# A change to a kernel

A Trainium2 kernel in raw Bass. Each change is traced through the code before it is run; then its result is given, and at the end why.

## The inputs

From the reference program:

~~~python
D_MODEL = 1024
BATCH = 1
SEQ = 256
DEPTH = 2
N_MIXERS = 2
N_RWKV_LAYERS = (DEPTH + 1) // 2
N_GMLP_LAYERS = DEPTH // 2
N_MEM = 256
RWKV_HEAD = 64
RWKV_HEADS = D_MODEL // RWKV_HEAD
LORA_DECAY = 64
LORA_AAA = 64
LORA_GATE = 160
GN_EPS = 64e-5
GMLP_CHUNK = 128
GMLP_WIDTH = 2 * D_MODEL
GMLP_GROUP_DIM = 128
GMLP_GROUPS = GMLP_WIDTH // GMLP_GROUP_DIM
XATTN_HEADS = 4
XATTN_HEAD_DIM = D_MODEL // XATTN_HEADS
D_FF = 2816
RMS_EPS = 1e-6
N_A_LAYERS = DEPTH // 2
N_B_LAYERS = DEPTH - N_A_LAYERS
A_HEADS = 8
A_KEY_DIM = 128
A_VAL_DIM = D_MODEL // A_HEADS
A_FORGET_DIM = A_HEADS * A_KEY_DIM
A_VAL_WIDTH = A_HEADS * A_VAL_DIM
A_IN_WIDTH = 2 * A_FORGET_DIM + 2 * A_VAL_WIDTH
A_CHUNK = 64
B_WINDOWS = (128, 512, 2048)
B_DILATIONS = (1, 4, 16)
B_GROUPS = 3
B_HEADS = 16
B_HEAD_DIM = D_MODEL // B_HEADS
B_QKV_WIDTH = B_GROUPS * B_HEADS * B_HEAD_DIM
B_BLOCK = 128
NUM_BUCKETS = 32
MAX_DISTANCE = 2048
EPS = 1e-6
_drawn_inputs = setup_inputs
def setup_inputs(seed=0):
    out = dict(first_inputs(seed))
    for name, value in second_inputs(seed + 1).items():
        if name != "x":
            out[name + "_2"] = value
    return out
def setup_inputs(seed=0):
    import zlib
    import numpy as np
    out = dict(_drawn_inputs(seed))
    spreads = {}
    factors = {'mem_norm': 4.624,
     'xattn_norm': 7.285,
     'rwkv_w1': 3.633,
     'rwkv_w2': 3.595,
     'rwkv_k_k': 2.846,
     'rwkv_ln_b': 6.795,
     'gmlp_v_norm': 5.664,
     'k_gain_2': 4.108,
     'b_q_gain_2': 3.857}
    for name, (base, spread) in spreads.items():
        noise = np.random.default_rng([zlib.crc32(name.encode()), seed]).standard_normal(out[name].shape)
        drawn = base * np.exp(spread * noise) if base else spread * noise
        out[name] = __import__('jax').numpy.asarray(drawn.astype(out[name].dtype))
    for name, factor in factors.items():
        out[name] = (out[name] * factor).astype(out[name].dtype)
    return out
~~~

## The kernel

This version passes the check below. Parts that the changes do not touch are left out, as marked.

~~~python
from contextlib import ExitStack
import math
import numpy as np
import concourse.bass as bass
from concourse import mybir
F32 = mybir.dt.float32
F32R = mybir.dt.float32r
I32 = mybir.dt.int32
ALU = mybir.AluOpType
ACT = mybir.ActivationFunctionType
AX = mybir.AxisListType
P = 128
T = 256
D = 1024
NC = D // P
F = 2816
FC = F // P
RING = 4
WIDE = FC // 2
EPS = 1e-6
KB = 1024
class Steps:
    def __init__(self, sem, counts):
        self.sem, self.counts, self.n = sem, counts, 0
    def done(self, ins, label):
        ins.then_inc(self.sem, 1)
        self.n += 1
        self.counts[label] = self.n
    def wait(self, eng, label):
        eng.wait_ge(self.sem, self.counts.get(label, 1))
class Stage:
    def __init__(self, name, tiles, per_tile, width):
        self.name, self.tiles, self.per_tile, self.width = name, tiles, per_tile, width
        self.slabs = tiles * per_tile
        self.iters = self.slabs // RING
        assert self.slabs % RING == 0
def pack_columns(names_and_widths):
    at, out = 0, {}
# ... lines 39 to 50 left out
COL, N_COLS = pack_columns(VECTORS)
# ... lines 52 to 54 left out
GROUPS = 3
# ... lines 56 to 93 left out
def plan(blocks):
    st = []
    for b in blocks:
        if b.startswith("ffn"):
            st.append(Stage(f"ffn_in{b[3]}", 2 * FC, 1, 8))
            st.append(Stage(f"ffn_out{b[3]}", NC, 2, WIDE))
# ... lines 100 to 117 left out
    for s in st:
        if s.name not in seen:
            seen.add(s.name)
            out.append(s)
    base, row = 0, {8: 0, WIDE: 0}
    for s in out:
        s.base, s.row = base, row[s.width]
# ... lines 125 to 131 left out
GAIN_OF = {"ffn0": "ffn1_norm0", "rwkv": "mix_norm0", "xattn0": "xattn_norm0", "ffn1": "ffn2_norm0",
# ... lines 133 to 136 left out
def run(eng, stage, body, between=None):
    if between:
        assert stage.iters == 2
        body(0, stage.width)
        between()
        body(1, stage.ahead)
        return
    full = stage.iters if stage.ahead == stage.width else stage.iters - 1
    if full > 1:
        with eng.Fori(0, full) as i:
            body(i, stage.width)
    elif full == 1:
        body(0, stage.width)
    if full < stage.iters:
        body(stage.iters - 1, stage.ahead)
def bcast(ap, n):
    return ap.unsqueeze(1).broadcast_to([P, n, ap.shape[-1]])
class Resources:
    def __init__(self, nc, ctx, io, counts):
# ... lines 156 to 158 left out
        def sem(name):
            return ctx.enter_context(nc.semaphore(name))
        self.raw = sb("raw", [P, RING, WIDE * P])
        self.hi = sb("hi", [P, RING, WIDE * P], F32R)
        self.lo = sb("lo", [P, RING, WIDE * P], F32R)
        self.X = sb("X", [P, NC, T])
# ... lines 165 to 172 left out
        self.base = -(-nc.sbuf_base // 64) * 64
        self.room = nc.sbuf_usable_end - self.base
        self.arena = sb("arena", [P, (self.room - 128) // 4])
        self.limit = self.room - 128
        self.Hh = self.at("Hh", 0, [P, NC, T], F32R)
        self.Hl = self.at("Hl", 8 * KB, [P, NC, T], F32R)
        self.memk = self.at("memk", 16 * KB, [P, NC, T])
        self.memv = self.at("memv", 24 * KB, [P, 2, D])
        self.Kh = self.at("Kh", 16 * KB, [P, NC, T], F32R)
        self.Kl = self.at("Kl", 24 * KB, [P, NC, T], F32R)
        self.RKV = self.at("RKV", 84 * KB, [P, T])
        self.gate = self.at("gate", 32 * KB, [P, 2, T])
        self.sgate = self.at("sgate", 34 * KB, [P, 2, T])
        self.up = self.at("up", 36 * KB, [P, 2, T])
        self.act32 = self.at("act32", 38 * KB, [P, 2, T])
# ... lines 188 to 193 stand in the diff
        self.hi_ready = sem("hi_ready")
        self.lo_ready = sem("lo_ready")
        self.slab_used = sem("slab_used")
        self.banks_freed = sem("banks_freed")
        self.h_hi, self.h_lo = sem("h_hi_ready"), sem("h_lo_ready")
        self.kv_hi, self.kv_lo = sem("kv_hi_ready"), sem("kv_lo_ready")
        self.sq_ready, self.sq_added = sem("square_ready"), sem("square_added")
        self.ss_ready, self.std_ready, self.rstd_ready = sem("sumsq_ready"), sem("std_ready"), sem("rstd_ready")
        self.gate_scaled, self.silu_done = sem("gate_scaled"), sem("silu_done")
        self.a_ready, self.ah_ready, self.al_ready = sem("a_ready"), sem("ah_ready"), sem("al_ready")
        self.gelu_done = sem("gelu_done")
        self.proj_act = sem("projection_activated")
        self.loaded = sem("small_loads")
        self.masks_loaded = sem("masks_loaded")
# ... lines 208 to 213 stand in the diff
        self.out_stored = sem("out_stored")
        self.pe_done = Steps(sem("mixer_products"), counts.setdefault("mixer_products", {}))
        self.act_done = Steps(sem("mixer_activations"), counts.setdefault("mixer_activations", {}))
        self.dve_done = Steps(sem("mixer_vectors"), counts.setdefault("mixer_vectors", {}))
        self.pool_done = Steps(sem("mixer_pool"), counts.setdefault("mixer_pool", {}))
        self.loads_before = 0
    def at(self, name, offset, shape, dt=F32):
        size = 4 * int(np.prod(shape[1:]))
        assert offset + size <= self.limit, (name, offset, size, self.limit)
        return self.nc.alloc_sbuf_tensor_at(name, shape, dt, offset=self.base + offset)
    def mask(self, name, n=1):
        i = MASKS.index(name)
# ... lines 226 to 230 left out
class Shared:
# ... lines 232 to 238 left out
    def act_hi(self, act, s, q, width, turn):
# ... lines 240 to 243 left out
        if not (isinstance(s, int) and s < RING):
            act.wait_ge(k.slab_used, s - (RING - 1))
        act.activation(k.hi[:, q, :w], k.raw[:, q, :w], ACT.Copy).then_inc(k.hi_ready, 1)
    def dve_lo(self, dve, s, q, width):
# ... lines 248 to 252 left out
        dve.tensor_tensor(k.lo[:, q, :w], k.raw[:, q, :w], k.hi[:, q, :w].bitcast(F32),
                          ALU.subtract).then_inc(k.lo_ready, 1)
    def sp_stage(self, sp, st):
        k = self.k
        src, w = (k.io["w8"], 8 * P) if st.width == 8 else (k.io["w11"], WIDE * P)
        def body(i, shift):
            for q in range(RING):
                s = st.base + RING * i + q
                if not (isinstance(s, int) and s < RING):
                    sp.wait_ge(k.lo_ready, s - (RING - 1))
                sp.dma_start(k.raw[:, q, :w], src[bass.ds(st.row + shift + RING * i + q, 1), :, :].rearrange(
                    "a p w -> p (a w)")).then_inc(k.landed[q], 16)
        if st.name == "gmlp_uv":
            half = st.iters // 2
            with sp.Fori(0, half) as i:
                body(i, RING * half)
            with sp.Fori(half, st.iters) as i:
                body(i, -RING * half)
            return
        first = 1 if st.base == 0 else 0
        if first:
            body(0, 0)
        if st.iters - first > 1:
            with sp.Fori(first, st.iters) as i:
                body(i, 0)
        elif st.iters > first:
            body(first, 0)
# ... lines 280 to 282 left out
    def pe_slab(self, pe, s, bank, moving, ready=None, chunks=range(NC), first=True, whole=True, spare=3):
        k, q = self.k, s % RING
        pe.wait_ge(k.lo_ready, s + 1)
        pe.wait_ge(k.banks_freed, RING + s + 1 - spare)
        out = bank[:, :T]
        for kc in chunks:
# ... lines 289 to 291 left out
            wh, wl = (w[:, q, kc * P:(kc + 1) * P] for w in (k.hi, k.lo))
            last = kc == NC - 1
            pe.matmul(out, wh, xh, start=first and kc == 0, stop=False)
            pe.matmul(out, wh, xl, start=False, stop=False)
            mm = pe.matmul(out, wl, xh, start=False, stop=last)
        if whole:
            mm.then_inc(k.slab_used, 1)
    def pe_keep_awake(self, pe, n, weights, moving=None):
        still = self.k.mask("identity", 2).rearrange("p a t -> p (a t)")
        for _ in range(n):
            pe.matmul(self.k.bank[5][:, :T], weights, still if moving is None else moving, start=True, stop=True)
    def keys_hi(self, act, c):
        k = self.k
        act.activation(k.Kh[:, c, :], k.X[:, c, :], ACT.Copy, scale=k.v1("kv_norm", c)).then_inc(k.kv_hi, 1)
    def keys_lo(self, dve, c):
        k = self.k
        dve.wait_ge(k.kv_hi, c + 1)
        dve.scalar_tensor_tensor(k.Kl[:, c, :], k.X[:, c, :], k.v1("kv_norm", c), k.Kh[:, c, :].bitcast(F32),
                                 ALU.mult, ALU.subtract).then_inc(k.kv_lo, 1)
    def act_stage(self, act, st, follow=None, between=None, split_first=False):
        k = self.k
        def body(i, ahead):
            for q in range(RING):
                if follow and not split_first:
                    follow(i, q)
                self.act_hi(act, st.base + RING * i + q + RING, q, ahead, st.base // RING + i + 1)
                if follow and split_first:
                    follow(i, q)
        run(act, st, body, between)
    def pe_stage(self, pe, st, moving, ready, between=None, after_first=None, late=False, rest=False, chunks_first=False, pair=False):
        k = self.k
        def first_pair(middle):
            for chunks in (range(st.width - 1), range(st.width - 1, st.width)):
                if chunks.start and middle:
                    middle()
                for q in range(2):
                    s, last = st.base + q, chunks.stop == st.width
                    if not last:
                        pe.wait_ge(k.lo_ready, s + 1)
                        pe.wait_ge(k.banks_freed, s + 1)
                    for kc in chunks:
                        ready(0, kc)
                        xh, xl = moving(0, kc)
                        wh, wl = (w[:, q, kc * P:(kc + 1) * P] for w in (k.hi, k.lo))
                        pe.matmul(k.bank[q][:, :T], wh, xh, start=kc == 0, stop=False)
                        pe.matmul(k.bank[q][:, :T], wh, xl, start=False, stop=False)
                        mm = pe.matmul(k.bank[q][:, :T], wl, xh, start=False, stop=last)
                    if last:
                        mm.then_inc(k.slab_used, 1)
        def body(i, skip=0, parted=False):
            for q in range(skip, RING):
                s, kg = st.base + RING * i + q, q % st.per_tile
                pe.wait_ge(k.lo_ready, s + 1)
                if kg == 0:
                    pe.wait_ge(k.banks_freed, s + 1)
                out = k.bank[q - kg][:, :T]
                for kc in range(st.width):
                    if q < st.per_tile:
                        ready(kg, kc)
                    xh, xl = moving(kg, kc)
                    wh, wl = (w[:, q, kc * P:(kc + 1) * P] for w in (k.hi, k.lo))
                    first, last = kg == kc == 0, kg == st.per_tile - 1 and kc == st.width - 1
                    pe.matmul(out, wh, xh, start=first, stop=False)
                    if parted and q == RING - 1 and kc == 3:
                        for cols in (slice(0, T - 64), slice(T - 64, T)):
                            pe.matmul(out[:, cols], wh, xl[:, cols], start=False, stop=False)
                    else:
                        pe.matmul(out, wh, xl, start=False, stop=False)
                    mm = pe.matmul(out, wl, xh, start=False, stop=last)
                mm.then_inc(k.slab_used, 1)
        def by_chunks():
            for kc in range(st.width):
                ready(0, kc)
                for q in range(RING):
                    if kc == 0:
                        pe.wait_ge(k.lo_ready, st.base + q + 1)
                        pe.wait_ge(k.banks_freed, st.base + q + 1)
                    xh, xl = moving(0, kc)
                    wh, wl = (w[:, q, kc * P:(kc + 1) * P] for w in (k.hi, k.lo))
                    pe.matmul(k.bank[q][:, :T], wh, xh, start=kc == 0, stop=False)
                    pe.matmul(k.bank[q][:, :T], wh, xl, start=False, stop=False)
                    mm = pe.matmul(k.bank[q][:, :T], wl, xh, start=False, stop=kc == st.width - 1)
                    if kc == st.width - 1:
                        mm.then_inc(k.slab_used, 1)
        if between:
            assert st.iters == 2
            body(0)
            between()
            body(1)
        elif chunks_first:
            by_chunks()
            with pe.Fori(1, st.iters) as i:
                body(i)
        elif rest:
            with pe.Fori(1, st.iters) as i:
                body(i)
        elif after_first:
            first_pair(None if late else after_first)
            if pair:
                return
            body(0, 2, parted=True)
            if late:
                after_first()
                self.pe_keep_awake(pe, 9, k.ones)
                body(1, parted=True)
            with pe.Fori(2 if late else 1, st.iters) as i:
                body(i)
        else:
# ... lines 400 to 405 stand in the diff
    def pe_stage_h(self, pe, st, after_first=None, late=False, rest=False, pair=False):
        k, n = self.k, self.split_n["pe"] - NC
        self.pe_stage(pe, st, lambda kg, kc: (k.Hh[:, kc, :], k.Hl[:, kc, :]),
                      lambda kg, kc: pe.wait_ge(k.h_lo, n + kc + 1), after_first=after_first, late=late, rest=rest, pair=pair)
    def dve_project(self, dve, st, dest, scaled=True, before=None, between=None):
        k = self.k
        if scaled:
            dve.wait_ge(k.rstd_ready, self.norm_n["dve"])
        def body(i, ahead):
            for q in range(RING):
                s = st.base + RING * i + q
                dve.wait_ge(k.slab_used, s + 1)
                if before:
                    before(i, q)
                if scaled:
                    ins = dve.tensor_tensor(dest(i, q), k.bank[q][:, :T], k.R[:], ALU.mult)
                else:
                    ins = dve.tensor_copy(dest(i, q), k.bank[q][:, :T])
                ins.then_inc(k.banks_freed, 1)
                self.dve_lo(dve, s + RING, q, ahead)
        run(dve, st, body, between)
    def prep(self, eng, e, src, gain, c, split=True, square=True, wait=None):
        k = self.k
        ns, nq = self.split_n[e] + c, self.square_n[e] + c
        if e == "act":
            if wait:
                wait(c)
            if split:
                eng.activation(k.Hh[:, c, :], src[:, c, :], ACT.Copy, scale=k.v1(gain, c)).then_inc(k.h_hi, 1)
# ... lines 435 to 438 left out
        else:
            if split:
                eng.wait_ge(k.h_hi, ns + 1)
                eng.scalar_tensor_tensor(k.Hl[:, c, :], src[:, c, :], k.v1(gain, c),
                                         k.Hh[:, c, :].bitcast(F32), ALU.mult, ALU.subtract).then_inc(k.h_lo, 1)
            if square:
# ... lines 445 to 449 left out
                else:
                    eng.wait_ge(k.sq_added, nq)
                    ins = eng.tensor_tensor(k.SQSUM[:], k.SQSUM[:], k.SQ[:, c % 2, :], ALU.add)
                ins.then_inc(k.sq_added, 1)
    def prep_all(self, eng, e, src, gain, split=True, square=True, wait=None):
        for c in range(NC):
            self.prep(eng, e, src, gain, c, split, square, wait)
# ... lines 457 to 460 left out
    def act_resid(self, act, st, gain, keys=False):
        k, split = self.k, gain not in UNSPLIT
        for c in range(NC):
            if c == NC - 1 and gain == "mix_norm0":
                act.preload_act_table_set("natural_log_exp_and_others")
            s = st.base + c * st.per_tile
            if st.per_tile == 1:
                self.act_hi(act, s + RING, s % RING, st.width if s + RING < st.base + st.slabs else st.ahead, s // RING + 1)
            if gain:
                self.prep(act, "act", k.X, gain, c, split,
                          wait=lambda _: act.wait_ge(k.banks_freed, RING + s + st.per_tile))
            if keys and c:
                self.keys_hi(act, c - 1)
            for kg in range(st.per_tile if st.per_tile > 1 else 0):
                w = st.width if s + kg + RING < st.base + st.slabs else st.ahead
                self.act_hi(act, s + kg + RING, (s + kg) % RING, w, (s + kg) // RING + 1)
        if gain:
# ... lines 478 to 484 stand in the diff
            dve.wait_ge(k.banks_freed, RING + st.base + (c + 1) * st.per_tile)
            self.prep(dve, "dve", k.X, gain, c, split)
# ... lines 487 to 492 stand in the diff
                prepare(c - 1)
            if gain and (c == NC - 1 or not late):
                prepare(c)
            if keys and c:
                self.keys_lo(dve, c - 1)
            for kg in range(st.per_tile):
                w = st.width if s + kg + RING < st.base + st.slabs else st.ahead
                self.dve_lo(dve, s + kg + RING, (s + kg) % RING, w)
        if gain:
            self.prepped("dve", split)
    def norm(self, eng, e, then=None):
        k, n = self.k, self.norm_n[e]
# ... lines 505 to 525 left out
            eng.activation(k.STD[:], k.bank[4][:, :T], ACT.Ln, bias=k.col(C_EPS), scale=1.0 / D).then_inc(k.std_ready, 1)
            eng.wait_ge(k.std_ready, n + 1)
            eng.activation(k.R[:], k.STD[:], ACT.Exp, scale=-0.5).then_inc(k.rstd_ready, 1)
        self.norm_n[e] += 1
class FeedForward:
    def __init__(self, sh, name, order, nxt, keys_next=False, keys_now=False):
        self.sh, self.k, self.n, self.next_gain = sh, sh.k, order, nxt
        self.keys_next, self.keys_now = keys_next, keys_now
        self.st_in, self.st_out = sh.stage[f"ffn_in{name[3]}"], sh.stage[f"ffn_out{name[3]}"]
    def pe(self, pe):
        sh, k = self.sh, self.k
        if self.n == 0:
            pe.wait_ge(k.x_loaded[0], 16)
# ... lines 539 to 547 stand in the diff
        if self.keys_now:
            sh.keys_hi(act, NC - 1)
        def body(i, ahead):
            for j in range(2):
                m, s = 2 * i + j, st.base + RING * i + 2 * j
                g = FC * self.n + m
                turn = st.base // RING + i + 1
                act.wait_ge(k.gate_scaled, g + 1)
                act.wait_ge(k.a_ready, g + 1)
                act.activation(k.sgate[:, j, :], k.gate[:, j, :], ACT.Silu).then_inc(k.silu_done, 1)
                sh.act_hi(act, s + RING, 2 * j, ahead, turn)
                sh.act_hi(act, s + 1 + RING, 2 * j + 1, ahead, turn)
                act.wait_ge(k.a_ready, g + 3)
                act.activation(k.Ah[:, bass.ds(m, 1), :].rearrange("p a t -> p (a t)"), k.act32[:, j, :],
                               ACT.Copy).then_inc(k.ah_ready, 1)
        run(act, st, body)
        sh.act_resid(act, self.st_out, self.next_gain, self.keys_next)
    def dve(self, dve):
        sh, k, st = self.sh, self.k, self.st_in
# ... lines 567 to 571 left out
        def body(i, ahead):
            for j in range(2):
                m, s = 2 * i + j, st.base + RING * i + 2 * j
                g = FC * self.n + m
                dve.wait_ge(k.slab_used, s + 1)
                dve.wait_ge(k.silu_done, g + 1)
                dve.tensor_tensor(k.gate[:, j, :], k.bank[2 * j][:, :T], k.R[:], ALU.mult).then_inc(k.gate_scaled, 1)
                sh.dve_lo(dve, s + RING, 2 * j, ahead)
                dve.wait_ge(k.slab_used, s + 2)
                dve.wait_ge(k.a_ready, g + 1)
                dve.tensor_tensor(k.up[:, j, :], k.bank[2 * j + 1][:, :T], k.R[:], ALU.mult).then_inc(k.banks_freed, 2)
                dve.wait_ge(k.silu_done, g + 3)
                dve.wait_ge(k.banks_freed, RING + s + 2)
                dve.wait_ge(k.al_ready, g + 1)
                dve.tensor_tensor(k.act32[:, j, :], k.sgate[:, j, :], k.up[:, j, :], ALU.mult).then_inc(k.a_ready, 1)
                sh.dve_lo(dve, s + 1 + RING, 2 * j + 1, ahead)
                dve.wait_ge(k.ah_ready, g + 1)
                dve.wait_ge(k.a_ready, g + 3)
                dve.tensor_tensor(k.Al[:, bass.ds(m, 1), :].rearrange("p a t -> p (a t)"), k.act32[:, j, :],
# ... lines 591 to 597 stand in the diff
        k = sh.k
        self.M = k.at("mem_x", 88 * KB, [P, NC, T])
        self.VT = k.at("mem_vt", k.A0 + 8 * KB, [P, NC, T])
    def pe_half(self, pe, i):
        sh, k, n = self.sh, self.k, self.sh.split_n["pe"]
        s, half = i // 2, i % 2
        sh.pe_slab(pe, self.st.base + s, k.bank[s], lambda kc: (k.Hh[:, kc, :], k.Hl[:, kc, :]),
                   (lambda kc: pe.wait_ge(k.h_lo, n + kc + 1)) if s == 0 else None, chunks=range(4 * half, 4 * half + 4),
                   first=half == 0, whole=half == 1, spare=RING)
    def pe_rest(self, pe):
        sh = self.sh
        sh.split_n["pe"] += NC
        sh.pe_stage_h(pe, self.st, rest=True)
    def pe_values(self, pe):
        k = self.k
        for b in range(4):
            pe.wait_ge(k.banks_freed, RING + self.st.base + NC + 2 * b + 2)
# ... lines 615 to 629 left out
        st = self.st
        self.sh.act_hi(act, st.base + s + RING, s % RING, st.width if s + RING < st.slabs else st.ahead, (st.base + s) // RING + 1)
    def dve_slab(self, dve, s):
        sh, k, st = self.sh, self.k, self.st
        at, q = st.base + s, s % RING
# ... lines 635 to 637 left out
        dve.wait_ge(k.slab_used, at + 1)
        dve.tensor_tensor(out, k.bank[q][:, :T], k.R[:], ALU.mult).then_inc(k.banks_freed, 1)
# ... lines 640 to 647 left out
class CrossAttention:
    HEADS, DH = 4, 256
    def __init__(self, sh, name, nxt):
        self.sh, self.k, self.name, self.next_gain = sh, sh.k, name, nxt
        self.sq, self.so = sh.stage[f"{name}_q"], sh.stage[f"{name}_o"]
        k = sh.k
        a, n = k.A0, name
# ... lines 655 to 659 left out
        self.st = k.at(n + "st", a + 32 * KB, [P, 4, 4, 2])
    def pe(self, pe):
        sh, k, n = self.sh, self.k, self.name
        sh.pe_first_stage(pe, self.sq)
        def scores(h):
            pe.wait_ge(k.banks_freed, RING + self.sq.base + 2 * h + 2)
# ... lines 666 to 702 left out
        sh.pe_stage(pe, self.so, lambda kg, kc: (self.Oh[:, kc, :], self.Ol[:, kc, :]),
                    lambda kg, kc: k.dve_done.wait(pe, f"{n}.ol{kc // 2}"))
    def act(self, act):
        sh, k, n = self.sh, self.k, self.name
# ... lines 707 to 728 left out
        sh.act_resid(act, self.so, self.next_gain)
    def dve(self, dve):
        sh, k, n = self.sh, self.k, self.name
        sh.norm(dve, "dve")
        sh.dve_project(dve, self.sq, lambda i, q: self.Q[:, bass.ds(RING * i + q, 1), :].rearrange("p a t -> p (a t)"))
        def maximum(h):
            k.pe_done.wait(dve, f"{n}.s{h}")
            src = k.bank[4 + h % 2][:].rearrange("p (b m) -> p b m", b=2)
            k.dve_done.done(dve.tensor_reduce(self.st[:, h, 0, :], src, AX.X, ALU.max), f"{n}.max{h}")
# ... lines 738 to 757 left out
        sh.dve_resid(dve, self.so, 1.0, self.next_gain)
class GatedMlp:
    G = 16
    def __init__(self, sh, name, nxt):
        self.sh, self.k, self.next_gain = sh, sh.k, nxt
        self.uv, self.so = sh.stage["gmlp_uv"], sh.stage["gmlp_o"]
        k, a = sh.k, sh.k.A0
# ... lines 765 to 778 left out
    def pe(self, pe):
        sh, k, G = self.sh, self.k, self.G
        sh.pe_first_stage(pe, self.uv, pair=True)
        def slab(s):
            sh.pe_slab(pe, self.uv.base + s, k.bank[s % RING], lambda kc: (k.Hh[:, kc, :], k.Hl[:, kc, :]), spare=RING)
        def square_sum():
            k.dve_done.wait(pe, f"g.add{G - 1}")
# ... lines 786 to 818 left out
        sh.pe_stage(pe, self.so, lambda kg, kc: (self.Gh[:, 8 * kg + kc, :], self.Gl[:, 8 * kg + kc, :]),
                    lambda kg, kc: k.dve_done.wait(pe, f"g.gl{(8 * kg + kc) // 2}"))
    def act(self, act):
        sh, k, st, G = self.sh, self.k, self.uv, self.G
# ... lines 823 to 828 left out
        def gelu(s):
            act.wait_ge(k.banks_freed, RING + st.base + s + 1)
            act.activation(self.VU[:, s, :], self.TMP[:, s % RING, :], ACT.Gelu_apprx_tanh).then_inc(k.gelu_done, 1)
        def square(s):
            act.wait_ge(k.gelu_done, RING + s + 1)
            if s >= 2:
                k.dve_done.wait(act, f"g.add{s - 2}")
# ... lines 836 to 864 left out
        sh.act_resid(act, self.so, self.next_gain)
    PRODUCTS = {6 + b if b < 6 else 2 * b + 1: (b,) for b in range(8)}
    def dve(self, dve):
        sh, k, st, G = self.sh, self.k, self.uv, self.G
        sh.norm(dve, "dve")
        dve.wait_ge(k.rstd_ready, sh.norm_n["dve"])
        def slab(s):
            dve.wait_ge(k.slab_used, st.base + s + 1)
            dve.wait_ge(k.gelu_done, s + 1)
            dve.tensor_tensor(self.TMP[:, s % RING, :], k.bank[s % RING][:, :T], k.R[:], ALU.mult).then_inc(k.banks_freed, 1)
            sh.dve_lo(dve, st.base + s + RING, s % RING, 8)
        def add(s):
            k.act_done.wait(dve, f"g.sq{s}")
            if s:
                k.dve_done.wait(dve, f"g.add{s - 1}")
                ins = dve.tensor_tensor(self.SS[:], self.SS[:], self.SQ[:, s % 2, :], ALU.add)
            else:
                ins = dve.tensor_copy(self.SS[:], self.SQ[:, 0, :])
            k.dve_done.done(ins, f"g.add{s}")
# ... lines 884 to 886 left out
        def mixed(b):
# ... lines 888 to 893 left out
            k.dve_done.done(dve.tensor_tensor(tmp, ps, bs, ALU.add), f"g.sv{b}")
# ... lines 895 to 903 left out
        for s in range(G):
            slab(s)
            if s:
                add(s - 1)
# ... lines 908 to 910 left out
        add(G - 1)
# ... lines 912 to 927 left out
        sh.dve_resid(dve, self.so, 1.0, self.next_gain)
class FinalNorm:
    def __init__(self, sh, name, nxt):
        self.sh, self.k, self.next_gain = sh, sh.k, nxt
# ... lines 932 to 934 left out
    def act(self, act):
        k = self.k
        self.sh.norm(act, "act")
        self.sh.prep_all(act, "act", k.X, self.next_gain, wait=lambda c: act.wait_ge(k.x_scaled, c + 1))
    def dve(self, dve):
# ... lines 940 to 942 left out
        for c in range(NC):
            dve.scalar_tensor_tensor(k.X[:, c, :], k.X[:, c, :], k.v1("final_norm", c), k.R[:],
                                     ALU.mult, ALU.mult).then_inc(k.x_scaled, 1)
        dve.wait_ge(k.x_scaled, NC)
        self.sh.prep_all(dve, "dve", k.X, self.next_gain)
class Hgrn2:
    H = 8
    def __init__(self, sh, name, nxt):
        self.sh, self.k, self.next_gain = sh, sh.k, nxt
        k, a = sh.k, sh.k.A0
# ... lines 953 to 984 left out
    def pe(self, pe):
        sh, k, H = self.sh, self.k, self.H
# ... lines 987 to 990 left out
        def gram(n):
# ... lines 992 to 1005 left out
            for b in range(self.quarters(n)):
# ... lines 1007 to 1010 left out
                elif n == 2:
                    pe.wait_ge(k.banks_freed, RING + g + NC)
# ... lines 1013 to 1018 left out
        def turn_values():
            pe.wait_ge(k.banks_freed, RING + g)
# ... lines 1021 to 1032 left out
        last = len(self.STEPS) - 1
        for n in range(1, last + 1):
# ... lines 1035 to 1041 left out
        for b in range(4):
            bank = k.bank[4 + b]
            k.dve_done.wait(pe, f"h.take{last}.{b}")
# ... lines 1045 to 1055 left out
        sh.pe_stage(pe, sh.stage["hgrn_o"], lambda kg, kc: (self.Oh[:, kc, :], self.Ol[:, kc, :]),
                    lambda kg, kc: k.dve_done.wait(pe, f"h.ol{kc // 2}"), chunks_first=True)
    def act(self, act):
        sh, k, H = self.sh, self.k, self.H
# ... lines 1060 to 1064 left out
        st = sh.stage["hgrn_q"]
        def silu(i, q):
            act.wait_ge(k.banks_freed, RING + st.base + RING * i + q + 1)
# ... lines 1068 to 1089 left out
        sh.act_stage(act, st, silu, split_first=True)
        sh.act_stage(act, sh.stage["hgrn_f"])
        act.wait_ge(k.banks_freed, RING + sh.stage["hgrn_f"].base + NC)
# ... lines 1093 to 1117 left out
        act.wait_ge(k.banks_freed, RING + sh.stage["hgrn_g"].base + NC)
# ... lines 1119 to 1137 left out
        sh.act_resid(act, sh.stage["hgrn_o"], self.next_gain)
    def dve(self, dve):
        sh, k, H, C = self.sh, self.k, self.H, self.C
# ... lines 1141 to 1149 left out
        d(dve.tensor_tensor(C[:, 4, :], C[:, 2, :], C[:, 3, :], ALU.add), "h.lbs")
# ... lines 1151 to 1190 left out
        def slab(x, dst, j):
            s = sh.stage[f"hgrn_{x}"].base + j
            dve.wait_ge(k.slab_used, s + 1)
            dve.tensor_tensor(dst[:, j, :], k.bank[s % RING][:, :T], k.R[:], ALU.mult).then_inc(k.banks_freed, 1)
            sh.dve_lo(dve, s + RING, s % RING, 8)
        def add_up(h):
            k.act_done.wait(dve, f"h.lnf{h}")
            for half in range(2):
                sl = slice(half * P, (half + 1) * P)
                k.dve_done.done(dve.tensor_tensor_scan(self.CUM[:, h, sl], k.ones, self.LV[1][:, h, sl], 0.0,
                                                       ALU.mult, ALU.add), f"h.cum{h}.{half}")
# ... lines 1202 to 1227 left out
        last = len(self.STEPS) - 1
        for n in range(2, last - 1):
# ... lines 1230 to 1232 left out
        multiply(last)
        for n in range(last - 2, last + 1):
# ... lines 1235 to 1255 left out
        sh.dve_resid(dve, sh.stage["hgrn_o"], 1.0, self.next_gain)
class Dilated:
    FIRST, ORDER = (tuple((x, g) for x in order for g in range(GROUPS)) for order in ("kqv", "qkv"))
    def __init__(self, sh, name, nxt):
        self.sh, self.k, self.next_gain = sh, sh.k, nxt
        k, a = sh.k, sh.k.A0
        nc = k.nc
        self.base = sh.stage["dil_k0"].base
# ... lines 1264 to 1272 left out
        self.st = k.at("dst", a + 37 * KB, [P, 4, 2, 2])
# ... lines 1274 to 1305 left out
    def sp(self, sp):
        sh, k = self.sh, self.k
        for c in range(NC):
            for x, g in self.order(c):
                s = self.slab(c, x, g)
                sp.wait_ge(k.lo_ready, s - (RING - 1))
                sh.sp_slab(sp, s % RING, sh.stage[f"dil_{x}{g}"].row + c)
    def pe(self, pe):
        sh, k = self.sh, self.k
# ... lines 1315 to 1350 left out
        s, last = self.so.base, NC - 1
        early, late = range(last - 2), range(last - 2, last - 1)
        sh.pe_slab(pe, s, k.bank[0], moving, ready, chunks=early, whole=False)
        self.pe_scores(pe, last, 0)
        for m in range(1, 3):
            sh.pe_slab(pe, s + m, k.bank[m], moving, chunks=early, whole=False)
        self.pe_values(pe, last)
        sh.pe_slab(pe, s + 3, k.bank[3], moving, chunks=early, whole=False, spare=RING)
        sh.pe_slab(pe, s, k.bank[0], moving, ready, chunks=late, first=False, whole=False)
        self.pe_transposes(pe, last, 1)
        for m in range(1, 4):
            sh.pe_slab(pe, s + m, k.bank[m], moving, chunks=late, first=False, whole=False, spare=RING)
        self.pe_transposes(pe, last, 0)
        self.pe_output(pe, last, 1)
        self.pe_output(pe, last, 0)
        for m in range(4):
            sh.pe_slab(pe, s + m, k.bank[m], moving, ready, chunks=range(last - 1, last), first=False, whole=False, spare=RING)
        for m in range(4):
            sh.pe_slab(pe, s + m, k.bank[m], moving, ready, chunks=range(last, NC), first=False, spare=RING)
# ... lines 1370 to 1380 left out
    def pe_values(self, pe, c):
        k = self.k
        k.dve_done.wait(pe, f"d.v{c}")
        k.dve_done.wait(pe, f"d.add{c}.1")
        if c == NC - 1:
            k.dve_done.wait(pe, f"d.ol{c - 1}")
        first, rest = (k.bank[b] for b in self.value_banks(c))
        for half in range(2):
            for g in range(GROUPS):
                j = GROUPS * half + g
                out = first[:, j * P:(j + 1) * P] if j < 4 else rest[:, (j - 4) * P:(j - 3) * P]
# ... lines 1392 to 1403 left out
    def pe_scores(self, pe, c, half):
# ... lines 1405 to 1414 left out
        queries, keys = (slice(0, P), slice(0, T)) if half else (slice(P, T), slice(0, P))
        for g in range(GROUPS):
            for e in range(2):
                f = slice(e * HEAD, (e + 1) * HEAD)
                ins = pe.matmul(self.score_bank(half, e, g), self.Q[z][f, g, queries], self.K[z][f, g, keys],
# ... lines 1420 to 1444 left out
    def act(self, act):
        sh, k = self.sh, self.k
# ... lines 1447 to 1488 left out
        last = NC - 1
        self.act_exp(act, last, 1)
        self.act_values(act, last)
        self.act_exp(act, last, 0)
        self.act_probabilities(act, last, 1)
        self.act_probabilities(act, last, 0)
        self.act_heads(act, last)
        sh.act_resid(act, self.so, self.next_gain)
    def act_load(self, act, c):
        k = self.k
        if c >= 2:
            k.dve_done.wait(act, f"d.add{c - 2}.0")
# ... lines 1501 to 1503 left out
    def act_squares(self, act, c, g):
        k = self.k
        act.wait_ge(k.banks_freed, RING + self.slab(c, "q", g) + 1)
# ... lines 1507 to 1524 left out
        k.act_done.done(act.activation(r, r, ACT.Exp, scale=-0.5), f"d.rq{c}")
    def act_values(self, act, c):
        k = self.k
        k.pe_done.wait(act, f"d.vt{c}")
        first, rest = (k.bank[b] for b in self.value_banks(c))
        flat = self.VT[:].rearrange("p h g f -> p (h g f)")
        k.act_done.done(act.activation(flat[:, :512], first[:], ACT.Copy), f"d.vt{c}")
# ... lines 1532 to 1540 left out
        k, at = self.k, self.block(half, 0, 0)
# ... lines 1542 to 1554 left out
    def dve(self, dve):
        sh, k = self.sh, self.k
        d = lambda ins, label: k.dve_done.done(ins, label)
        kg, qg = (k.vec[:, COL[n]:COL[n] + GROUPS] for n in ("k_gain", "q_gain"))
        d(dve.scalar_tensor_tensor(self.GG[:], kg, HEAD ** -0.5, qg, ALU.mult, ALU.mult), "d.gg")
        for c in range(NC):
            z = c % 2
            for i, (x, g) in enumerate(self.order(c)):
# ... lines 1563 to 1565 left out
                dve.wait_ge(k.slab_used, s + 1)
# ... lines 1567 to 1573 left out
                ins.then_inc(k.banks_freed, 1)
                if g == GROUPS - 1:
                    dve.wait_ge(k.banks_freed, RING + s + 1)
# ... lines 1577 to 1592 left out
        last = NC - 1
        self.dve_bias(dve, last, 0)
        self.dve_normalize(dve, last, 1)
        self.dve_normalize(dve, last, 0)
        self.dve_heads(dve, last)
        sh.dve_resid(dve, self.so, 1.0, self.next_gain)
# ... lines 1599 to 1604 left out
    def dve_bias(self, dve, c, half):
# ... lines 1606 to 1610 left out
        for g in range(GROUPS):
            for e in range(2):
# ... lines 1613 to 1616 left out
                label = f"d.wide{c}" if half and g < 2 else f"d.add{c}.{half}"
                k.dve_done.done(dve.scalar_tensor_tensor(out, self.score_bank(half, e, g), R[:, g, e:e + 1], bias,
                                                         ALU.mult, ALU.add), label)
        k.dve_done.wait(dve, f"d.add{c}.{half}")
# ... lines 1621 to 1638 left out
class Rwkv7:
# ... lines 1640 to 1644 left out
    def __init__(self, sh, name, nxt):
        self.sh, self.k, self.next_gain = sh, sh.k, nxt
        k = sh.k
        self.st = {x: sh.stage[f"rwkv_{x}"] for x in "rkvo"}
# ... lines 1649 to 1655 left out
        self.R, self.K, self.V, self.SIG, self.A, self.G = (big(n, kb) for n, kb in
            (("R", 72), ("K", 80), ("V", 48), ("SIG", 88), ("A", 96), ("G", 56)))
# ... lines 1658 to 1704 left out
    def pe(self, pe):
        sh, k, st = self.sh, self.k, self.st
        sh.norm(pe, "pe")
        sh.pe_keep_awake(pe, 9, k.ones)
        def project(x, between=None):
            hi, lo = self.split[x]
            sh.pe_stage(pe, st[x], lambda kg, kc: (hi[:, kc, :], lo[:, kc, :]),
                        lambda kg, kc: k.dve_done.wait(pe, f"r.rlo{kc}" if x == "r" else f"r.{x}lo"), between,
# ... lines 1713 to 1724 left out
        for x, bank, cols in (("g", 7, slice(0, P)), ("h", 4, slice(P, 2 * P))):
# ... lines 1726 to 1756 left out
        hi, lo = self.split["k"]
        for s in range(NC):
            sh.pe_slab(pe, st["k"].base + s, k.bank[s % RING], lambda kc: (hi[:, kc, :], lo[:, kc, :]), spare=RING)
# ... lines 1760 to 1766 left out
        sh.pe_stage(pe, st["o"], lambda kg, kc: (self.Oh[:, kc, :], self.Ol[:, kc, :]),
                    lambda kg, kc: k.dve_done.wait(pe, f"r.ol{kc}"))
    def pe_round(self, pe, n):
# ... lines 1770 to 1783 left out
        first = ("v0", "rb", "g1", "l", "v1", "t1", "v2", "g2", "t2")
# ... lines 1785 to 1788 left out
        for step in first if n < 0 else second if n == 0 else other:
            if step in steps:
                steps[step]()
    def pe_values(self, pe, n):
        k, sh, base = self.k, self.sh, self.st["v"].base
        hi, lo = self.split["v"]
        def part(s, half):
# ... lines 1796 to 1808 left out
            chunks = range(NC) if half is None else range(4 * half, 4 * half + 4)
            sh.pe_slab(pe, base + s, k.bank[self.VALUE_BANKS[s]], lambda kc: (hi[:, kc, :], lo[:, kc, :]), chunks=chunks,
                       first=half != 1, whole=half != 0, spare=2 if s == 2 else RING)
# ... lines 1812 to 1817 left out
        k, sh, c = self.k, self.sh, NC - 1
# ... lines 1819 to 1866 left out
    def pe_before(self, pe, c):
        k, z, AR = self.k, c % 2, self.ar(c)
        def l():
# ... lines 1870 to 1872 left out
            elif c:
                k.dve_done.wait(pe, "r.max2")
                k.dve_done.wait(pe, "r.g2b0")
                pe.wait_ge(k.banks_freed, RING + self.st["v"].base + 5)
# ... lines 1877 to 1891 left out
        def g1():
            if c == 0:
                pe.wait_ge(k.banks_freed, RING + self.st["v"].base)
            elif c == 1:
                pe.wait_ge(k.banks_freed, RING + self.st["v"].base + 6)
# ... lines 1897 to 1903 left out
        def t1():
            if c >= 2:
                k.dve_done.wait(pe, f"r.ys{c - 2}")
            elif c:
                k.act_done.wait(pe, "r.t10")
                pe.wait_ge(k.banks_freed, RING + self.st["v"].base + 8)
            else:
                pe.wait_ge(k.banks_freed, RING + self.st["v"].base + 1)
# ... lines 1912 to 1915 left out
        def t2():
            if c >= 2:
                k.dve_done.wait(pe, f"r.ht{c - 2}")
            elif c:
                k.act_done.wait(pe, "r.t20")
                pe.wait_ge(k.banks_freed, RING + self.st["v"].base + 7)
# ... lines 1922 to 1938 left out
    def pe_invert(self, pe, c):
# ... lines 1940 to 1943 left out
        for lv in range(1, self.LEVELS + 1):
            def product(out, left, right):
                return pe.matmul(out, left, right, start=True, stop=True, skip_group_check=True)
            def e(lv=lv):
                if lv == 1:
                    if c == 0:
                        pe.wait_ge(k.banks_freed, RING + self.st["v"].base + 3)
# ... lines 1951 to 1974 left out
    def pe_after(self, pe, c):
# ... lines 1976 to 1978 left out
        half_of = {0: (0, 0), 1: (0, 2), 2: (1, 1)}
# ... lines 1980 to 2007 left out
        def gt():
# ... lines 2009 to 2011 left out
            for j in (1, 2):
                hf, n = half_of[j]
# ... lines 2014 to 2017 left out
        def u_():
# ... lines 2019 to 2022 left out
            for j in range(3):
                hf, n = half_of[j]
# ... lines 2025 to 2069 left out
    def act(self, act):
        sh, k, st = self.sh, self.k, self.st
# ... lines 2072 to 2080 left out
        def split(x, src):
            for half in range(2):
                sl = slice(4 * half, 4 * half + 4)
                k.dve_done.wait(act, f"r.x{x}{half}")
                d(act.activation(self.split[x][0][:, sl, :], src[:, sl, :], ACT.Copy), f"r.{x}hi{half}")
# ... lines 2086 to 2096 left out
        for n in range(12):
# ... lines 2098 to 2104 left out
            else:
                dst, b = (self.SIG, "w0") if kind == "w" else (self.A, "a0")
# ... lines 2107 to 2111 left out
        for s in range(NC):
            self.act_high(act, "k", s)
            if s == 1:
                act.wait_ge(k.banks_freed, RING + st["k"].base + 1)
# ... lines 2116 to 2130 left out
        sh.act_resid(act, st["o"], self.next_gain)
    def act_keys(self, act, p):
# ... lines 2133 to 2138 left out
        d(act.activation(self.TA[:], self.A[:, p, :], ACT.Identity, bias=self.OMA[:, p:p + 1], scale=k.v1("k_a", p)), f"r.ta{p}")
        d(act.activation(self.NA[:], self.A[:, p, :], ACT.Copy, scale=-1.0), f"r.na{p}")
    def act_high(self, act, x, s):
        base = self.st[x].base
# ... lines 2143 to 2163 left out
        after, before, pre, post = 0 <= a < NC, 0 <= b < NC, p < NC, 0 <= o < NC
# ... lines 2165 to 2235 left out
    def dve(self, dve):
        sh, k, st = self.sh, self.k, self.st
# ... lines 2238 to 2244 left out
        def mixed(x, j, dst):
            for c in range(NC):
                d(dve.scalar_tensor_tensor(dst[:, c, :], self.DX[:, c, :], k.v1(f"mu{j}", c), self.H[:, c, :], ALU.mult, ALU.add),
                  f"r.x{x}{c // 4}")
        def hidden(c):
            d(dve.scalar_tensor_tensor(self.H[:, c, :], k.X[:, c, :], k.v1("mix_norm0", c), k.R[:], ALU.mult, ALU.mult), f"r.h{c}")
# ... lines 2251 to 2254 left out
        def first_mixed(c):
            k.dve_done.wait(dve, f"r.dx{c}")
            d(dve.scalar_tensor_tensor(self.XR[:, c, :], self.DX[:, c, :], k.v1("mu0", c), self.H[:, c, :], ALU.mult, ALU.add), f"r.xr{c}")
# ... lines 2258 to 2261 left out
        def low(x, src):
            for half in range(2):
                sl = slice(4 * half, 4 * half + 4)
                k.act_done.wait(dve, f"r.{x}hi{half}")
                d(dve.tensor_tensor(self.split[x][1][:, sl, :], src[:, sl, :], self.split[x][0][:, sl, :].bitcast(F32), ALU.subtract), f"r.{x}lo")
# ... lines 2267 to 2282 left out
        d(dve.tensor_scalar(self.OMA[:], k_a, -1.0, 1.0, ALU.mult, ALU.add), "r.oma")
        k.act_done.wait(dve, "r.l27")
        keys = [self.dve_keys(dve, p) for p in range(2)]
# ... lines 2286 to 2301 left out
    def dve_round(self, dve, n):
# ... lines 2303 to 2327 left out
        first = ("max", "g1a", "g1b", "v0", "l", "w0", "kn", "v1", "w1", "g2a", "g2b", "v2", "w2")
# ... lines 2329 to 2343 left out
    def dve_slab(self, dve, x, s):
        k = self.k
        dve.wait_ge(k.slab_used, self.st[x].base + s + 1)
        bank, out = (s % RING, self.K) if x == "k" else (self.VALUE_BANKS[s], self.V)
        dve.tensor_copy(out[:, s, :], k.bank[bank][:, :T]).then_inc(k.banks_freed, 1)
# ... lines 2349 to 2408 left out
    def dve_invert(self, dve, c):
# ... lines 2410 to 2414 left out
        for lv in range(1, self.LEVELS + 1):
# ... lines 2416 to 2422 left out
            def cc(lv=lv, b=b):
                def add(t, us, s, ps, label):
# ... lines 2425 to 2468 left out
        sh, k, st = self.sh, self.k, self.st
# ... lines 2470 to 2534 left out
def make_blocks(sh, blocks):
    out, n_ffn = [], 0
    flow = [b for b in blocks if b != "mem"]
    for n, b in enumerate(flow):
        nxt = flow[n + 1] if n + 1 < len(flow) else None
        gain = "final_norm" if nxt == "final" else GAIN_OF.get(nxt)
# ... lines 2541 to 2547 left out
def program(nc, io, blocks, counts):
    with ExitStack() as ctx:
        k = Resources(nc, ctx, io, counts)
        sh = Shared(k, blocks)
        first = GAIN_OF[[b for b in blocks if b != "mem"][0]]
        st0 = sh.stages[0]
        memory = Memory(sh) if "mem" in blocks else None
        sh.memory = memory
        body = make_blocks(sh, blocks)
# ... lines 2557 to 2559 left out
        def _(sp):
            for half in range(2):
                sl = slice(NC // 2 * half, NC // 2 * (half + 1))
                sp.dma_start(k.X[:, sl, :], io["x"][:, sl, :]).then_inc(k.x_loaded[half], 16)
# ... lines 2564 to 2577 left out
            sp.wait_ge(k.banks_freed, RING + sh.n_slabs)
            for c in range(0, NC, 2):
                sp.dma_start(io["out"][:, c:c + 2, :], k.X[:, c:c + 2, :]).then_inc(k.out_stored, 16)
# ... lines 2581 to 2607 left out
        def _(dve):
            dve.sem_inc(k.banks_freed, RING)
            dve.sem_inc(k.silu_done, 2)
            dve.sem_inc(k.a_ready, 2)
            dve.sem_inc(k.al_ready, 2)
# ... lines 2613 to 2685 left out
    for st in plan(blocks)[0]:
# ... lines 2687 to 2722 left out
~~~

## The check

Each version is built for the chip and then run in the instruction-level simulator with its race detector on. The run must end, and the outputs must be finite and agree with the reference within bounds. A version can fail by a data race, a semaphore race, a deadlock, NaN or inf, wrong values, a read of memory that it has not written, or a refusal by the build. The simulator fills memory that was never written with NaN and refuses most reads of bytes that still belong to an earlier tile. The race detector takes semaphore waits and drains, with what follows from them, as order. Queue order serves between TensorE's matmuls and transposes, except in the row-tile case below; on another engine it does not order a compute instruction's write after an earlier compute instruction's read, whatever the distance. It also counts as data races, when nothing orders them, two engines on one PSUM bank and 32-partition quadrant, reads included; two matmuls from different row tiles of one tiling mode into one bank and quadrant; and two Pool instructions in which different Q7 cores both read or both write the same 16 partitions, the cores being counted from each operand's start partition. A wait on an engine's compute instruction covers its earlier compute instructions. Most reads of SBUF or PSUM bytes last written under another tensor's name are refused, padding included.

## Change 1, to the kernel above

~~~diff
--- before.py
+++ after.py
@@ -188,6 +188,7 @@
         self.A0 = 40 * KB
         self.Ah = self.at("Ah", self.A0, [P, FC, T], F32R)
         self.Al = self.at("Al", self.A0 + 22 * KB, [P, FC, T], F32R)
+        self.Ahl = self.at("Ahl", self.A0, [P, 2, FC, T], F32R)
         self.bank = [ctx.enter_context(nc.psum_tensor(f"bank{b}", [P, 512], F32)) for b in range(8)]
         self.ident, self.ones, self.head_ones = self.mask("identity"), self.mask("ones"), self.mask("head_ones")
         self.landed = [sem(f"slab_landed{q}") for q in range(RING)]
@@ -208,6 +209,7 @@
         self.x_loaded = [sem(f"x_half{h}_loaded") for h in range(2)]
         self.mem_loaded = [sem(f"mem_half{h}_loaded") for h in range(2)]
         self.x_scaled = sem("x_scaled")
+        self.x_half_added = sem("x_half_added")
         self.mixer_loads = sem("mixer_loads")
         self.mixer_stores = sem("mixer_stores")
         self.pair_loaded = [sem(f"pair_loaded{q}") for q in range(2)]
@@ -400,6 +402,27 @@
             body(0, parted=True)
             with pe.Fori(1, st.iters) as i:
                 body(i)
+    def pe_out_merged(self, pe, st, done):
+        k = self.k
+        def body(i, wait=False):
+            for q in range(RING):
+                s, kg = st.base + RING * i + q, q % 2
+                pe.wait_ge(k.lo_ready, s + 1)
+                if kg == 0:
+                    pe.wait_ge(k.banks_freed, s + 1)
+                out = k.bank[q - kg]
+                for kc in range(WIDE):
+                    if wait and q < 2:
+                        pe.wait_ge(k.al_ready, done + WIDE * kg + kc + 1)
+                    f = WIDE * kg + kc
+                    wh, wl = (w[:, q, kc * P:(kc + 1) * P] for w in (k.hi, k.lo))
+                    first, last = f == 0, f == FC - 1
+                    pe.matmul(out[:], wh, k.Ahl[:, :, f, :], start=first, stop=last)
+                    mm = pe.matmul(out[:, :T], wl, k.Ah[:, f, :], start=False, stop=last)
+                mm.then_inc(k.slab_used, 1)
+        body(0, wait=True)
+        with pe.Fori(1, st.iters) as i:
+            body(i)
     def pe_first_stage(self, pe, st, late=False, pair=False):
         self.split_n["pe"] += NC
         self.pe_stage_h(pe, st, lambda: self.norm(pe, "pe"), late, pair=pair)
@@ -478,7 +501,7 @@
             self.prepped("act", split)
             if gain != "mix_norm0":
                 act.preload_act_table(ACT.Sqrt)
-    def dve_resid(self, dve, st, coef, gain, keys=False):
+    def dve_resid(self, dve, st, coef, gain, keys=False, half_of=None):
         k, split = self.k, gain not in UNSPLIT
         late = st.per_tile == 1
         def prepare(c):
@@ -487,6 +510,10 @@
         for c in range(NC):
             s = st.base + c * st.per_tile
             dve.wait_ge(k.slab_used, s + st.per_tile)
+            if half_of is not None:
+                dve.scalar_tensor_tensor(k.X[:, c, :], k.bank[s % RING][:, T:], coef, k.X[:, c, :],
+                                         ALU.mult, ALU.add).then_inc(k.x_half_added, 1)
+                dve.wait_ge(k.x_half_added, NC * half_of + c + 1)
             dve.scalar_tensor_tensor(k.X[:, c, :], k.bank[s % RING][:, :T], coef, k.X[:, c, :],
                                      ALU.mult, ALU.add).then_inc(k.banks_freed, st.per_tile)
             if gain and late and c:
@@ -539,9 +566,7 @@
             sh.pe_keep_awake(pe, 5, k.X[:, 0, :P], k.X[:, 1, :])
         sh.pe_first_stage(pe, self.st_in, late=self.n == 0)
         done = 2 + FC * self.n
-        sh.pe_stage(pe, self.st_out,
-                    lambda kg, kc: (k.Ah[:, kg * WIDE + kc, :], k.Al[:, kg * WIDE + kc, :]),
-                    lambda kg, kc: pe.wait_ge(k.al_ready, done + WIDE * kg + kc + 1))
+        sh.pe_out_merged(pe, self.st_out, done)
     def act(self, act):
         sh, k, st = self.sh, self.k, self.st_in
         sh.norm(act, "act", ACT.Silu)
@@ -591,7 +616,7 @@
                                   k.Ah[:, bass.ds(m, 1), :].rearrange("p a t -> p (a t)").bitcast(F32),
                                   ALU.subtract).then_inc(k.al_ready, 1)
         run(dve, st, body)
-        sh.dve_resid(dve, self.st_out, 0.5, self.next_gain, self.keys_next)
+        sh.dve_resid(dve, self.st_out, 0.5, self.next_gain, self.keys_next, half_of=self.n)
 class Memory:
     def __init__(self, sh):
         self.sh, self.k, self.st = sh, sh.k, sh.stage["mem_kv"]
~~~

### Trace

1. The hunks, in order.
- Hunk 1 adds the tensor `Ahl`, F32R, shape [P, 2, FC, T], at offset `A0`.
- Hunk 2 adds the semaphore `x_half_added`.
- Hunk 3 adds `pe_out_merged`: banks `q - kg` over all 512 columns, waits on `lo_ready`, `banks_freed` and `al_ready`, reads of `hi`, `lo`, `Ahl` and `Ah`, and an increment of `slab_used`.
- Hunk 4 adds the parameter `half_of` to `dve_resid`.
- Hunk 5 adds a DVE read of `bank[s % RING][:, T:]` into `X`, with an increment of and a wait on `x_half_added`.
- Hunk 6 replaces `pe_stage` on `st_out` by `pe_out_merged`.
- Hunk 7 passes `half_of=self.n`.

2. Layout of `Ahl`. FC = 2816/128 = 22 and T = 256, so `Ah` holds 22·256·4 = 22528 bytes per partition, from 40 KiB to 62 KiB. `Al` starts at `A0 + 22 * KB` and runs from 62 KiB to 84 KiB. `Ahl` takes 2·22528 = 45056 bytes, from 40 KiB to 84 KiB. It ends where `Al` ends, so the assert in `at` holds and no new space is taken. `Ahl[:, 0, f, :]` lies on the bytes of `Ah[:, f, :]`, and `Ahl[:, 1, f, :]` on those of `Al[:, f, :]`. The addresses agree.

3. Is the new operand legal? `k.Ahl[:, :, f, :]` is [128, 2, 256], with an outer free step of 22·256 = 5632 elements. That step is below the 32768 at which the 16-bit step field fails, and it is less than one row of 11264 elements, so it stays inside the partition. The output `out[:]` is [128, 512] fp32, one bank. The Trainium skill, PSUM — Partial Sum Buffer, allows one matmul at most 512 fp32 columns, which this meets exactly. Whether the builder wants the flat output and the 3-D moving operand to match dim by dim is not printed, and the Trainium skill does not say.

4. Accumulation flags, one tile. With `per_tile` 2, q = 0 and 1 go to bank 0 and q = 2 and 3 to bank 2. For q = 0, f runs 0..10, and for q = 1, f runs 11..21. At f = 0 the wide matmul has `start=True`: it clears the bank's bits and writes all 512 columns. The narrow one then adds `wl·Ah` on columns 0..255. At f = 21 both carry `stop=last`. The same page states that the last-matmul flag has no effect on hardware, so the narrow matmul still adds. Whether the group check (the code passes `skip_group_check=True` elsewhere) refuses a matmul without start after a stop is not printed. This is a possible refusal, not a shown one.

5. Arithmetic. Columns 0..255 end with Σ wh·Ah + wl·Ah, and columns 256..511 with Σ wh·Al. The DVE adds 0.5 times each half to `X`. The total equals the old three-term sum up to rounding order.

6. PE waits against the removed call. The old `body` waited on `lo_ready ≥ s + 1`, on `banks_freed ≥ s + 1` at kg = 0, and on `al_ready` for q < 2. The first two are kept. The third is kept for i = 0 only. For n = 0, done = 2, so the waits run 3..13 for q = 0 and 14..24 for q = 1. `al_ready` starts at 2 from `dve.sem_inc(k.al_ready, 2)` and gains 22, so the value 24 is reached. Later trips (iters = 16/4 = 4, i = 1..3) follow on the same PE queue after the count of 24 was seen, so the missing waits are implied. The `parted` split, which is also dropped, changed only the shapes of matmuls.

7. Bank reuse with the upper half now live. With base b, tile c = 0 sits in bank 0 at s = b. Tile c = 2 reuses bank 0 at s = b + 4 and waits for `banks_freed ≥ b + 5`. The count stands at RING + b on entry, and tile 0's second DVE instruction adds 2, giving b + 6. That increment comes after `dve.wait_ge(k.x_half_added, ...)`, so the read of `[:, T:]` is complete before the bank is released. The last tile, c = 7, has s = b + 14 in bank 2 and waits for b + 15. The count reaches b + 16 after tile 5, which also used bank 2. The banks are ordered.

8. The new DVE instruction and its neighbours. It waits for `slab_used ≥ s + 2`, which the last narrow matmul raises, and a wait on that instruction covers the wide one before it. It has one PSUM input. Its write of `X[:, c, :]` is ordered before the second instruction's read by `x_half_added`. For n = 0 the waits are 1..8, and for n = 1 they are 9..16. One engine increments the semaphore by 1 each time. The counts are right if `order` numbers the feed-forward blocks 0, 1, 2, …, which `g = FC * self.n + m` also requires. Earlier readers of `X` stand as for the old instruction, since both sit behind the same `slab_used` wait.

9. Who writes the bytes under the name `Ahl`? The printed writers of this range in the feed-forward block are two. ACT writes `act.activation(k.Ah[:, bass.ds(m, 1), :]..., k.act32[:, j, :], ACT.Copy)`. DVE writes `dve.tensor_tensor(k.Al[:, bass.ds(m, 1), :]..., ALU.subtract)`. The diff changes neither line. `Ahl` is new, so no older line can name it, and its only use is the read in `pe_out_merged`. `at` calls `alloc_sbuf_tensor_at(name, ...)` with a new name, which gives a separate tensor and not a view of `Ah`.

10. Following that to the first read. In the first feed-forward block, i = 0, q = 0, kc = 0, the PE passes `al_ready ≥ 3` and issues `pe.matmul(out[:], wh, k.Ahl[:, :, 0, :], start=True, ...)`. It reads bytes 40960..41983 of the arena, last written as `Ah`, and bytes 63488..64511, last written as `Al`. The check refuses most reads of bytes last written under another tensor's name. The read is properly ordered, so it is no race, and the values would be right, but the names differ on every schedule.

11. Weighing. The waits, bank reuse and arithmetic close in steps 5 to 8. Two doubts remain, the shape match of step 3 and the double stop of step 4. The shape match would come first if real, but both rest on unprinted behaviour. The fault of steps 9 and 10 follows from printed lines and is certain once the simulator reaches the first output matmul of the first feed-forward block. The forecast is a refused read of `Ahl` over bytes that belong to `Ah` and `Al`.

Verdict before the run: it reads memory that it has not written, or goes out of bounds (chance of passing: 7 in 100).

### Result

The version read memory that it had not written, or went out of bounds.

~~~text
RuntimeError: Attempt to read data for sbuf tensor Ahl_62 (id: 32) accessed memory that's potentially conflicting with
  - Ah_60 (line 225, 
~~~

## Trying a fix

Step 10 found this fault. `Ahl_62` (id 32) is the tensor that the first wide output matmul reads, and `Ah_60` is the conflicting owner, allocated at line 225 in `at`; the message is cut after that. Writers and reader must share one allocation.

~~~diff
--- before.py
+++ after.py
@@ -187,7 +187,6 @@
         self.act32 = self.at("act32", 38 * KB, [P, 2, T])
         self.A0 = 40 * KB
-        self.Ah = self.at("Ah", self.A0, [P, FC, T], F32R)
-        self.Al = self.at("Al", self.A0 + 22 * KB, [P, FC, T], F32R)
         self.Ahl = self.at("Ahl", self.A0, [P, 2, FC, T], F32R)
+        self.Ah, self.Al = self.Ahl[:, 0, :, :], self.Ahl[:, 1, :, :]
         self.bank = [ctx.enter_context(nc.psum_tensor(f"bank{b}", [P, 512], F32)) for b in range(8)]
         self.ident, self.ones, self.head_ones = self.mask("identity"), self.mask("ones"), self.mask("head_ones")
@@ -418,6 +417,7 @@
                     wh, wl = (w[:, q, kc * P:(kc + 1) * P] for w in (k.hi, k.lo))
                     first, last = f == 0, f == FC - 1
-                    pe.matmul(out[:], wh, k.Ahl[:, :, f, :], start=first, stop=last)
-                    mm = pe.matmul(out[:, :T], wl, k.Ah[:, f, :], start=False, stop=last)
+                    parts = [(out[:], wh, k.Ahl[:, :, f, :]), (out[:, :T], wl, k.Ah[:, f, :])]
+                    for n, (dst, w, x) in enumerate(parts[::-1] if last else parts):
+                        mm = pe.matmul(dst, w, x, start=first and n == 0, stop=last and n == 1)
                 mm.then_inc(k.slab_used, 1)
         body(0, wait=True)
~~~

`Ah` and `Al` become views of `Ahl`, so the writes and the wide read carry one name at unchanged addresses. The second edit meets the doubt of step 4: at f = 21 the narrow product goes first and the wide one closes all 512 columns, with every term kept. No count or space total changes. The remaining risks are a dynamic slice taken from a view and left-out uses of `Ah` that want a tensor; a pass is likely. Chance of passing: 80 in 100.

The patched version passed the check.

The pass confirms that one allocation for both halves satisfies the check's rule (the patched version was not run on a chip). The first hunk changes names, not addresses or waits, so it quiets the check while the program does the same. The second reorders the products at f = 21 and leaves the stop flag on the wide one alone; no run tested it alone, so its need is unproven. The wide product is kept, and nothing is given up.

## Why change 1 failed

The deciding rule is the check's own: most reads of bytes last written under another tensor's name are refused. Before the change, these lines were safe because the old output call read `k.Ah` and `k.Al` under the same names that ACT and DVE wrote. Only the checker objects: by the code, the bytes hold the right values and `al_ready` orders the read (chip not run).

The trace in hindsight. Steps 9 and 10 decided it: a new name with a reader and no writer. The run reached the simulator, so the build accepted the flat `out[:]` against the 3-D moving operand (step 3); the patched version keeps that shape. The build also accepted the two `stop=last` flags of step 4. Whether the simulator would refuse them at f = 21 was not run, as the refusal likely came earlier, and the patched version sets the flag on the wide product alone. Step 8's numbering of `order` rested partly on left-out lines; the patched version keeps `half_of=self.n`.

To carry over. When a change overlays a new `at(...)` tensor on existing buffers to read them, list who writes those bytes and under which name. A second allocation at the same offset is a different tensor to the checker, while slices of one allocation share its name.
